# A change to a kernel

A Trainium2 kernel in raw Bass. Each change is traced through the code before it is run; then its result is given, and at the end why.

## The inputs

From the reference program:

~~~python
D_MODEL = 1024
BATCH = 1
SEQ = 128
DEPTH = 1
DEC_BATCH = 1
DEC_SEQ = 1024
PAST_LEN = 256
GRID_W = 64
MIX_WIDTH = D_MODEL
HG_WIDTH = MIX_WIDTH // 2
HG_HEAD_DIM = 128
HG_HEADS = HG_WIDTH // HG_HEAD_DIM
ATT_WIDTH = MIX_WIDTH - HG_WIDTH
HEAD_DIM = 64
N_HEADS = ATT_WIDTH // HEAD_DIM
N_KV_HEADS = 2
KV_WIDTH = N_KV_HEADS * HEAD_DIM
IN_WIDTH = 5 * HG_WIDTH + ATT_WIDTH + 2 * KV_WIDTH
D_FF = 128 * ((8 * D_MODEL // 3 + 127) // 128)
CHUNK = 16
Q_BLOCK = 128
ROPE_THETA = 10000.0
N_MOD = 9
ALPHA = (2.0 * DEPTH) ** 0.25
BETA = (8.0 * DEPTH) ** -0.25
LN_EPS = 1e-6
RMS_EPS = 1e-6
f32 = jnp.float32
kernel_name = "hymba_hgrn2_gqa_macaron_deepnorm_prefix_dit_step"
_drawn_inputs = setup_inputs
def setup_inputs(seed: int = 0) -> dict:
    key = jax.random.key(seed)
    ks = jax.random.split(key, 24)
    nrm = lambda k, shape, scale: scale * jax.random.normal(k, shape, f32)
    d = D_MODEL
    col_scale = jnp.ones((IN_WIDTH,), f32)
    col_scale = col_scale.at[HG_WIDTH:2 * HG_WIDTH].set(BETA).at[IN_WIDTH - KV_WIDTH:].set(BETA)
    return {
        "x_prompt": nrm(ks[0], (BATCH, SEQ, d), 1.0),
        "x_sample": nrm(ks[1], (DEC_BATCH, DEC_SEQ, d), 1.0),
        "cache_k": nrm(ks[2], (DEC_BATCH, DEPTH, PAST_LEN, N_KV_HEADS, HEAD_DIM), 1.0),
        "cache_v": nrm(ks[3], (DEC_BATCH, DEPTH, PAST_LEN, N_KV_HEADS, HEAD_DIM), 0.5),
        "state_hgrn_fwd": nrm(ks[4], (DEC_BATCH, DEPTH, HG_HEADS, HG_HEAD_DIM, HG_HEAD_DIM), 0.5),
        "state_hgrn_bwd": nrm(ks[5], (DEC_BATCH, DEPTH, HG_HEADS, HG_HEAD_DIM, HG_HEAD_DIM), 0.5),
        "c": nrm(ks[6], (DEC_BATCH, d), 1.0),
        "c_ctx": nrm(ks[7], (d,), 1.0),
        "w_mod": nrm(ks[8], (DEPTH, d, N_MOD * d), 0.5 * d ** -0.5),
        "b_mod": nrm(ks[9], (DEPTH, N_MOD * d), 0.02),
        "w_ffn1_in": nrm(ks[10], (DEPTH, d, 2 * D_FF), BETA * d ** -0.5),
        "w_ffn1_out": nrm(ks[11], (DEPTH, D_FF, d), BETA * D_FF ** -0.5),
        "w_ffn2_in": nrm(ks[12], (DEPTH, d, 2 * D_FF), BETA * d ** -0.5),
        "w_ffn2_out": nrm(ks[13], (DEPTH, D_FF, d), BETA * D_FF ** -0.5),
        "w_in": nrm(ks[14], (DEPTH, d, IN_WIDTH), d ** -0.5) * col_scale,
        "w_out": nrm(ks[15], (DEPTH, MIX_WIDTH, d), BETA * MIX_WIDTH ** -0.5),
        "q_norm_g": 1.0 + nrm(ks[16], (DEPTH, HEAD_DIM), 0.05),
        "k_norm_g": 1.0 + nrm(ks[17], (DEPTH, HEAD_DIM), 0.05),
        "hg_norm_g": 1.0 + nrm(ks[18], (DEPTH, HG_WIDTH), 0.05),
        "lb_logits_fwd": nrm(ks[19], (DEPTH + 1, HG_WIDTH), 0.5),
        "lb_logits_bwd": nrm(ks[20], (DEPTH + 1, HG_WIDTH), 0.5),
        "ln_g": 1.0 + nrm(ks[21], (DEPTH, 3, d), 0.05),
        "ln_b": nrm(ks[22], (DEPTH, 3, d), 0.02),
    }
def setup_inputs(seed=0):
    import zlib
    import numpy as np
    out = dict(_drawn_inputs(seed))
    spreads = {}
    factors = {'cache_k': 8.0,
     'cache_v': 8.0,
     'state_hgrn_fwd': 8.0,
     'state_hgrn_bwd': 8.0,
     'w_ffn1_in': 3.286,
     'w_ffn1_out': 3.288,
     'w_ffn2_in': 3.384,
     'w_ffn2_out': 3.376,
     'q_norm_g': 8.0,
     'hg_norm_g': 8.0}
    for name, (base, spread) in spreads.items():
        noise = np.random.default_rng([zlib.crc32(name.encode()), seed]).standard_normal(out[name].shape)
        drawn = base * np.exp(spread * noise) if base else spread * noise
        out[name] = __import__('jax').numpy.asarray(drawn.astype(out[name].dtype))
    for name, factor in factors.items():
        out[name] = (out[name] * factor).astype(out[name].dtype)
    return out
~~~

## The kernel

This version passes the check below. Parts that the changes do not touch are left out, as marked.

~~~python
from contextlib import ExitStack
import numpy as np
import concourse.bass as bass
from concourse import mybir
ALU = mybir.AluOpType
ACT = mybir.ActivationFunctionType
F32 = mybir.dt.float32
F16 = mybir.dt.float16
F32R = mybir.dt.float32r
I32 = mybir.dt.int32
AX_X = mybir.AxisListType.X
P = 128
D = 1024
# ... lines 14 to 16 left out
NT = TOK // P
CTX_T = N_LAT // P
CH = 384
NCH = TOK // CH
TPC = CH // P
FF = 2816
NB = FF // P
GB = 2
NG = NB // GB
# ... lines 26 to 44 left out
class Plan:
    def __init__(self, nc, base):
        self.nc, self.at = nc, base
    def __call__(self, name, shape, dt=F32):
        size = int(np.prod(shape[1:])) * (2 if dt == F16 else 4)
        t = self.nc.alloc_sbuf_tensor_at(name, shape, dt, offset=self.at)
        self.at += (size + 31) // 32 * 32
        assert self.at <= self.nc.sbuf_usable_end, (name, self.at, self.nc.sbuf_usable_end)
        return t
class Chain:
    def __init__(self, eng, sem):
        self.eng, self.sem, self.n = eng, sem, 0
    def __call__(self, ins):
        self.n += 1
        ins.then_inc(self.sem, 1)
        self.eng.wait_ge(self.sem, self.n)
class LoopChain(Chain):
    def begin(self, i, per, before=0):
        self.per, self.n, self.base = per, 0, i * per + before
    def __call__(self, ins):
        self.n += 1
        ins.then_inc(self.sem, 1)
        self.eng.wait_ge(self.sem, self.base + self.n)
    def end(self):
        assert self.n == self.per, self.n
def power_of_two(nc, link, bound, q, s):
    link(nc.vector.tensor_scalar(q.bitcast(I32), bound.bitcast(I32), EXPONENT, None, ALU.bitwise_and))
    link(nc.vector.tensor_scalar(q, q, TINY, FULL, ALU.max, ALU.mult))
    link(nc.vector.reciprocal(s, q))
def spread_max(nc, K, out, column):
    return nc.tensor.matmul(out, column.broadcast_to([P, P]), K.ident[:], start=True, stop=True)
def largest(nc, out, x):
    return nc.vector.tensor_reduce(out, x, AX_X, ALU.max, apply_absolute_value=True)
class Feed:
    def __init__(self, K, ctx, nc, tag, src, tmp, banks, scale_i, shift_i):
        self.K, self.nc, self.src, self.tmp, self.banks = K, nc, src, tmp, banks
        self.scale_i, self.shift_i = scale_i, shift_i
        sem = lambda n: K.semaphore(f"{tag}_{n}")
        self.turned, self.affine, self.hi, self.lo = sem("turned"), sem("affine"), sem("feed_hi"), sem("feed_lo")
    def turn(self, pe, wait_chunk):
        for c in range(NCH):
            wait_chunk(c)
            for k in range(KT):
                n = c * KT + k
                if n >= 4:
                    pe.wait_ge(self.affine, n - 3)
                for j in range(TPC):
                    t = c * TPC + j
                    last = self.nc.tensor.transpose(self.banks[n % 4][:, j * P:(j + 1) * P],
                                                    self.src[:, t, k * P:(k + 1) * P], self.K.ident[:])
                last.then_inc(self.turned, 1)
    def scale(self, act):
        K, nc = self.K, self.nc
        for c in range(NCH):
            for k in range(KT):
                n = c * KT + k
                act.wait_ge(self.turned, n + 1)
                if n >= 2:
                    act.wait_ge(self.lo, n - 1)
                cuts = [(0, CH, 0)] if c < NCH - 1 else [(0, CH - P, 0), (CH - P, CH, 1)]
                for a, b, v in cuts:
                    last = nc.scalar.activation(self.tmp[n % 2][:, a:b], self.banks[n % 4][:, a:b], ACT.Identity,
                                                bias=K.mod[:, self.shift_i * KT + k, v:v + 1],
                                                scale=K.mod[:, self.scale_i * KT + k, v:v + 1])
# ... lines 109 to 121 stand in the diff
        self.res_src, self.out_dst, self.gB, self.bB, self.xo = res_src, out_dst, gB, bB, xo
        sem = lambda n: K.semaphore(f"{tag}_{n}")
        self.gate = place(f"{tag}_gate_rows", [P, 2, D])
        self.xs = place(f"{tag}_residual", [P, D])
        self.st = place(f"{tag}_stats", [P, 2, 6])
        self.mv = place(f"{tag}_meanvar", [P, NT, 2])
        self.rs = place(f"{tag}_rstd", [P, NT])
        self.half = place(f"{tag}_minus_half", [P, 1])
        self.gates, self.rows = sem("gate_rows_loaded"), sem("ln_rows_loaded")
        self.res, self.res_used = sem("residual_loaded"), sem("residual_used")
        self.chain, self.bn, self.rstd, self.z = sem("norm_chain"), sem("bn_done"), sem("rstd_done"), sem("z_done")
        self.pool_chain, self.xo_done, self.stored = sem("pool_chain"), sem("xo_done"), sem("x_stored")
    def load(self, sp, affine_free):
        K = self.K
        for v in range(2):
            sp.dma_start(self.gate[:, v, :], K.mod_rows[v:v + 1, self.gate_i * D:(self.gate_i + 1) * D]
                         .broadcast_to([P, D])).then_inc(self.gates, 16)
        sp.dma_start(self.xs[:], self.res_src(0)).then_inc(self.res, 16)
        affine_free()
        sp.dma_start(self.gB, K.ln_g[self.ln_i:self.ln_i + 1, :].broadcast_to([P, D])).then_inc(self.rows, 16)
        sp.dma_start(self.bB, K.ln_b[self.ln_i:self.ln_i + 1, :].broadcast_to([P, D])).then_inc(self.rows, 16)
        for t in range(1, NT + 2):
            if t < NT:
                sp.wait_ge(self.res_used, t)
                sp.dma_start(self.xs[:], self.res_src(t)).then_inc(self.res, 16)
            if t >= 2:
                sp.wait_ge(self.xo_done, t - 1)
                sp.dma_start(self.out_dst(t - 2), self.xo).then_inc(self.stored, 16)
        sp.wait_ge(self.stored, 16 * NT)
    def start(self, dve):
        self.link = Chain(dve, self.chain)
    def sums(self, dve, t, Y, src=None, freed=None, inv=None):
        nc, v = self.nc, int(t == CTX_T)
        if t == 0:
            dve.wait_ge(self.gates, 32)
        if inv is None:
            ins = nc.vector.tensor_tensor(Y[:, t, :], Y[:, t, :] if src is None else src, self.gate[:, v, :], ALU.mult)
        else:
            ins = nc.vector.scalar_tensor_tensor(Y[:, t, :], src, inv, self.gate[:, v, :], ALU.mult, ALU.mult)
        if freed is not None:
            ins.then_inc(freed, 1)
            dve.wait_ge(freed, t + 1)
        else:
            self.link(ins)
        dve.wait_ge(self.res, 16 * (t + 1))
        nc.vector.scalar_tensor_tensor(Y[:, t, :], self.xs[:], ALPHA, Y[:, t, :], ALU.mult, ALU.add).then_inc(self.res_used, 1)
        dve.wait_ge(self.res_used, t + 1)
        if t:
            dve.wait_ge(self.bn, t)
        for h in range(2):
            self.link(nc.vector.bn_stats(self.st[:, h, :], Y[:, t, h * 512:(h + 1) * 512]))
        nc.vector.bn_aggr(self.mv[:, t, :], self.st[:]).then_inc(self.bn, 1)
    def unit(self, dve, t, Y):
        dve.wait_ge(self.bn, t + 1)
        dve.wait_ge(self.rstd, t + 1)
# ... lines 177 to 182 stand in the diff
            dve.wait_ge(self.stored, 16 * t)
        dve.wait_ge(self.z, t + 1)
        self.link(nc.vector.tensor_tensor(self.xo, Y[:, t, :], self.gB, ALU.mult))
        nc.vector.tensor_tensor(self.xo, self.xo, self.bB, ALU.add).then_inc(self.xo_done, 1)
    def pool(self, gp):
        nc = self.nc
        link = Chain(gp, self.pool_chain)
        link(nc.gpsimd.memset(self.half[:], -0.5))
        def rstd(t):
            gp.wait_ge(self.bn, t + 1)
            link(nc.gpsimd.tensor_scalar(self.rs[:, t:t + 1], self.mv[:, t, 1:2], EPS, None, ALU.add))
            nc.gpsimd.tensor_tensor(self.rs[:, t:t + 1], self.rs[:, t:t + 1], self.half[:], ALU.pow).then_inc(self.rstd, 1)
        for t in range(NT):
            rstd(t)
def modulation_phase(nc, K, place, banks):
    with ExitStack() as ctx:
        sem = lambda n: K.semaphore(f"mod_{n}")
        rows1 = place("param_rows_1", [P, P])
        rows2 = place("param_rows_2", [C_END - P, P])
        silu = place("silu_cond", [P, KT, 2])
        wbuf = [place(f"w_mod_{i}", [P, KT, D]) for i in range(2)]
        tmp = [place(f"mod_tmp_{i}", [P, CH]) for i in range(2)]
        bounce = place("mod_bounce", [P, 2, P])
        ncol = place("mod_scratch", [P, 16, 2])
        bounds = place("mod_bounds", [P, 8])
        feed = Feed(K, ctx, nc, "mod", K.Y, tmp, [banks[i] for i in range(4)], 1, 0)
        p_col, p_mod, p_spread = banks[4], banks[5], K.wide[3]
        rows_in, ident_ok, cols_t, cols_ok, silu_ok = (sem(n) for n in ("rows_in", "ident_ok", "cols_turned", "cols_ok", "silu_ok"))
        w_in = [sem("w_in_even"), sem("w_in_odd")]
        w_used, chain, mod_ok = (sem(n) for n in ("w_used", "chain", "mod_ok"))
        bound_ok, bound_in = sem("bounds_ready"), sem("bounds_spread")
        x_in, pool_chain, r_turned, r_ok, r_out = (sem(n) for n in ("x_in", "pool_chain", "rows_turned", "rows_ok", "rows_out"))
        w_mod = K.w_mod[0].rearrange("(k p) n -> p k n", p=P)
        block = ctx.enter_context(nc.Block())
        @block.sync
        def _(sp):
            vec = lambda a, n: a.rearrange("(j p) -> j p", p=P) if n else a
            sp.dma_start(rows1[C_BMOD:C_LNG, :], K.b_mod[0].rearrange("(j p) -> j p", p=P)).then_inc(rows_in, 16)
            sp.dma_start(rows1[C_LNG:C_LNB, :], K.ln_g.rearrange("l (j p) -> (l j) p", p=P)).then_inc(rows_in, 16)
            sp.dma_start(rows1[C_LNB:C_C, :], K.ln_b.rearrange("l (j p) -> (l j) p", p=P)).then_inc(rows_in, 16)
            sp.dma_start(rows1[C_C:C_CCTX, :], K.c[0].rearrange("(j p) -> j p", p=P)).then_inc(rows_in, 16)
            sp.dma_start(rows2[0:C_LBF - P, :], K.c_ctx.rearrange("(j p) -> j p", p=P)).then_inc(rows_in, 16)
            sp.dma_start(rows2[C_LBF - P:C_LBB - P, :], K.lb_f.rearrange("l (j p) -> (l j) p", p=P)).then_inc(rows_in, 16)
            sp.dma_start(rows2[C_LBB - P:C_HGN - P, :], K.lb_b.rearrange("l (j p) -> (l j) p", p=P)).then_inc(rows_in, 16)
            sp.dma_start(rows2[C_HGN - P:C_END - P, :], K.hg_g[0].rearrange("(j p) -> j p", p=P)).then_inc(rows_in, 16)
            for m in range(N_MOD):
                if m >= 2:
                    sp.wait_ge(w_used, m - 1)
                sp.dma_start(wbuf[m % 2][:], w_mod[:, :, m * D:(m + 1) * D]).then_inc(w_in[m % 2], 16)
                if m == 1:
                    for t in range(NT):
                        sp.dma_start(K.Y[:, t, :], K.x_rows(t)).then_inc(x_in, 16)
            for v in range(2):
                sp.wait_ge(r_ok, v + 1)
                sp.dma_start(K.mod_rows[v].rearrange("(j p) -> j p", p=P), bounce[0:72, v, :]).then_inc(r_out, 16)
            sp.wait_ge(r_out, 32)
        @block.gpsimd
        def _(gp):
            link = Chain(gp, pool_chain)
            link(nc.gpsimd.memset(K.ident[:], 0.0))
            nc.gpsimd.affine_select(out=K.ident[:], in_=K.ident[:], compare_op=ALU.not_equal, fill=1.0, base=0,
                                    pattern=[[-1, P]], channel_multiplier=1).then_inc(ident_ok, 1)
        @block.tensor
        def _(pe):
# ... lines 247 to 266 left out
            feed.turn(pe, lambda c: pe.wait_ge(x_in, 16 * NT) if c == 0 else None)
        @block.scalar
        def _(act):
# ... lines 270 to 276 left out
            feed.scale(act)
        @block.vector
        def _(dve):
# ... lines 280 to 286 left out
            link(largest(nc, bounds[:, 0:1], K.Y[:].rearrange("p t d -> p (t d)")))
# ... lines 288 to 327 left out
            for c in range(NCH):
                feed.rest(dve, c)
def ffn_phase(nc, K, place, banks, tag, w_in, w_out, res_src, out_dst, gate_i, ln_i, feed_i, unit_i):
    with ExitStack() as ctx:
        sem = lambda n: K.semaphore(f"{tag}_{n}")
        Y = K.Y
        win = [[place(f"{tag}_win_{s}_{x}", [P, 2, KT, P], F16) for x in ("hi", "lo")] for s in range(2)]
        raw_at = place.at
        wraw = [place(f"{tag}_win_raw_{s}", [P, 2, KT, P]) for s in range(2)]
        gB = nc.alloc_sbuf_tensor_at(f"{tag}_ln_g_rows", [P, D], F32, offset=raw_at)
        bB = nc.alloc_sbuf_tensor_at(f"{tag}_ln_b_rows", [P, D], F32, offset=raw_at + 4 * D)
        wout = [place(f"{tag}_wout_{x}", [P, GB, D], F16) for x in ("hi", "lo")]
        out_at = place.at
        oraw = [place(f"{tag}_wout_raw_{s}", [P, D]) for s in range(GB)]
        xo = nc.alloc_sbuf_tensor_at(f"{tag}_x_row", [P, D], F32, offset=out_at)
        hf = [place(f"{tag}_h_{x}", [P, GB, TOK]) for x in ("even", "odd")]
        h = [place(f"{tag}_h_{x}", [P, GB, TOK], F16) for x in ("hi", "lo")]
        sa = [place(f"{tag}_silu_{i}", [P, CH]) for i in range(2)]
        rmax, wmax, wq, ws, winv = (place(f"{tag}_win_{n}", [P, 2]) for n in ("row_max", "max", "unit", "scale", "inverse"))
        omax, oq, os_ = (place(f"{tag}_wout_{n}", [P, GB]) for n in ("max", "unit", "scale"))
        hmax = place(f"{tag}_h_max", [P, GB, NCH])
        hrow = place(f"{tag}_h_row_max", [P, GB])
        htop, hall, hq, hs = (place(f"{tag}_h_{n}", [P, 1]) for n in ("top", "all_max", "unit", "scale"))
        hfac = place(f"{tag}_h_factor", [P, GB])
        norm = Norm(K, ctx, nc, tag, place, ln_i, gate_i, res_src, out_dst, gB[:], bB[:], xo[:])
        feed = None
        if feed_i is not None:
            feed = Feed(K, ctx, nc, tag, Y, sa, banks[0:4], *feed_i)
        pa, pu, py = banks[0:2], banks[2:4], banks[4:7]
        h_all, w_all = banks[7][:, 0:P], [banks[7][:, P:2 * P], banks[7][:, 2 * P:3 * P]]
        raw_in = [sem("win_loaded_even"), sem("win_loaded_odd")]
        w_max, w_spread, w_scale, in_hi, in_lo = (sem(n) for n in ("win_max", "win_max_spread", "win_scaled", "win_hi", "win_lo"))
        out_in = [sem("wout_loaded_even"), sem("wout_loaded_odd")]
        o_scale, out_hi, out_lo = sem("wout_scaled"), sem("wout_hi"), sem("wout_lo")
        au, silu, hprod, h_hi, h_lo = sem("au_ready"), sem("silu_done"), sem("h_done"), sem("h_hi"), sem("h_lo")
        h_max, h_spread, h_scale = sem("h_max"), sem("h_max_spread"), sem("h_scaled")
        y_ready, y_added, chain = sem("y_ready"), sem("y_added"), sem("chain")
        wi_v = w_in[0].rearrange("(k p) (s n) -> p s k n", p=P, s=2)
        wo_v = w_out[0].rearrange("(b p) n -> p b n", p=P)
        block = ctx.enter_context(nc.Block())
        UPG = GB * NCH
        HPG = 2 * NT
        @block.sync
        def _(sp):
            def load_in(blk, par):
                for s in range(2):
                    sp.dma_start(wraw[par][:, s], wi_v[:, s, :, bass.ds(blk * P, P)]).then_inc(raw_in[par], 16)
            def load_out(blk, par):
                sp.dma_start(oraw[par][:], wo_v[:, bass.ds(blk, 1), :]).then_inc(out_in[par], 16)
            def group(i):
                sp.wait_ge(in_lo, i * GB + 2)
                load_in(i * GB + 3, 1)
                sp.wait_ge(in_lo, i * GB + 3)
                load_in(i * GB + 4, 0)
                sp.wait_ge(out_lo, i * GB + GB)
                for b in range(GB):
                    load_out(i * GB + (GB + b), b)
            load_in(0, 0)
            load_in(1, 1)
            for b in range(GB):
                load_out(b, b)
            sp.wait_ge(in_lo, 1)
            load_in(2, 0)
            group(0)
            with sp.Fori(1, NG - 2, 1) as i:
                group(i)
            sp.wait_ge(in_lo, NB - 2)
            load_in(NB - 1, 1)
            sp.wait_ge(out_lo, NB - GB)
            for b in range(GB):
                load_out(NB - GB + b, b)
            norm.load(sp, lambda: sp.wait_ge(in_lo, NB))
        @block.tensor
        def _(pe):
            def up(i, b, c):
                blk = i * GB + b
                u = i * UPG + (b * NCH + c)
                if c == 0:
                    pe.wait_ge(in_lo, blk + 1)
                pe.wait_ge(hprod, u + 1)
                s = (b * NCH + c) % 2
                for half, bank in ((0, pa[s]), (1, pu[s])):
                    n = 0
                    for k in range(KT):
                        for w, a in PASSES:
                            last = nc.tensor.matmul(bank[:, 0:CH], win[b][w][:, half, k, :],
                                                    K.A[a][:, k, c * CH:(c + 1) * CH],
                                                    start=(n == 0), stop=(n == 3 * KT - 1))
                            n += 1
                last.then_inc(au, 1)
            def spread_win(blk, par):
                pe.wait_ge(w_max, blk + 1)
                pe.wait_ge(w_scale, blk)
                spread_max(nc, K, w_all[par], rmax[:, par:par + 1]).then_inc(w_spread, 1)
            def spread_h(i, last=False):
                pe.wait_ge(h_max, i + 1)
                pe.wait_ge(w_scale, i * GB + (GB if last else GB + 1))
                spread_max(nc, K, h_all, htop[:]).then_inc(h_spread, 1)
            def down(i):
                pe.wait_ge(out_lo, i * GB + GB)
                for t in range(NT):
                    pe.wait_ge(h_lo, i * UPG + GB * (t // TPC + 1))
                    for half in range(2):
                        m = 2 * t + half
                        pe.wait_ge(y_added, i * HPG + m + 1)
                        n = 0
                        for b in range(GB):
                            for a, w in PASSES:
                                last = nc.tensor.matmul(py[m % 3], h[a][:, b, t * P:(t + 1) * P],
                                                        wout[w][:, b, half * 512:(half + 1) * 512],
                                                        start=(n == 0), stop=(n == 3 * GB - 1))
                                n += 1
                        last.then_inc(y_ready, 1)
            def group(i, first=False, last=False):
                up(i, 0, 0)
                if not first:
                    spread_h(i - 1)
                spread_win(i * GB + 1, 1)
                up(i, 0, 1)
                up(i, 0, 2)
                if not last:
                    if not first:
                        pe.wait_ge(h_scale, i)
                    pe.wait_ge(w_scale, i * GB + 2)
                    spread_win(i * GB + 2, 0)
                if not first:
                    down(i - 1)
                for c in range(NCH):
                    up(i, 1, c)
            pe.wait_ge(w_max, 1)
            spread_max(nc, K, w_all[0], rmax[:, 0:1]).then_inc(w_spread, 1)
            group(0, first=True)
            with pe.Fori(1, NG - 1, 1) as i:
                group(i)
            group(NG - 1, last=True)
            spread_h(NG - 1, last=True)
            down(NG - 1)
            if feed:
                feed.turn(pe, lambda c: pe.wait_ge(norm.z, TPC * (c + 1)))
        @block.scalar
        def _(act):
# ... lines 469 to 508 left out
            if feed:
                feed.scale(act)
        @block.vector
        def _(dve):
# ... lines 513 to 525 left out
            def win_lo(blk, par):
                dve.wait_ge(in_hi, blk + 1)
                nc.vector.scalar_tensor_tensor(win[par][1][:], wraw[par][:], ws[:, par:par + 1], win[par][0][:],
                                               ALU.mult, ALU.subtract).then_inc(in_lo, 1)
# ... lines 530 to 563 left out
            def hidden_lo(i, par):
                for c in range(NCH):
                    for b in range(GB):
                        at = slice(c * CH, (c + 1) * CH)
                        dve.wait_ge(h_hi, i * UPG + (c * GB + b + 1))
                        nc.vector.scalar_tensor_tensor(h[1][:, b, at], hf[par][:, b, at], hfac[:, b:b + 1], h[0][:, b, at],
                                                       ALU.mult, ALU.subtract).then_inc(h_lo, 1)
            def add(i, t, fresh=False):
                for half in range(2):
                    m = 2 * t + half
                    dst = Y[:, t, half * 512:(half + 1) * 512]
                    dve.wait_ge(y_ready, i * HPG + m + 1)
                    if fresh:
                        ins = nc.vector.tensor_scalar(dst, py[m % 3], hq[:], None, ALU.mult)
                    else:
                        ins = nc.vector.scalar_tensor_tensor(dst, py[m % 3], hq[:], dst, ALU.mult, ALU.add)
                    ins.then_inc(y_added, 1)
            def group(i, par, n, first=False, fresh=False, last=False):
                if not last:
                    win_max(i * GB + 2, 0, n + 1)
                if not first:
                    dve.wait_ge(h_lo, i * UPG - UPG)
                product(i, par, 0, 0)
                if not first:
                    hidden_scale(i - 1)
                win_scale(i * GB + 1, 1)
                if not first:
                    hidden_lo(i - 1, 1 - par)
                win_lo(i * GB + 1, 1)
                product(i, par, 0, 1)
                product(i, par, 0, 2)
                if not last:
                    win_scale(i * GB + 2, 0)
                if not first:
                    if not fresh:
                        dve.wait_ge(y_added, (i - 1) * HPG + 3)
                    for t in range(NT):
                        add(i - 1, t, fresh)
                if not last:
                    win_lo(i * GB + 2, 0)
                wout_scale(i)
                product(i, par, 1, 0)
                wout_lo(i)
                product(i, par, 1, 1)
                if not last:
                    win_max(i * GB + 3, 1, n + 1)
                product(i, par, 1, 2)
                hidden_max(i)
            link.begin(0, 0)
            win_max(0, 0, 0)
            win_max(1, 1, 0)
            win_scale(0, 0)
            win_lo(0, 0)
            group(0, 0, 0, first=True)
            link.at = link.n
            per = 24
            link.begin(1, per, link.at - per)
            group(1, 1, 1, fresh=True)
            link.end()
            with dve.Fori(2, NG - 1, 2) as i:
                link.begin(i, per, link.at - per)
                group(i, 0, i)
                link.end()
                link.begin(i + 1, per, link.at - per)
                group(i + 1, 1, i + 1)
                link.end()
            link.begin(NG - 1, per, link.at - per)
            group(NG - 1, 0, NG - 1, last=True)
            hidden_scale(NG - 1, last=True)
            hidden_lo(NG - 1, 0)
            norm.start(dve)
            for t in range(NT + 1):
                if t < NT:
                    add(NG - 1, t)
                    dve.wait_ge(y_added, (NG - 1) * HPG + 2 * t + 5)
# ... lines 639 to 647 stand in the diff
def qkv_phase(nc, K, place, banks):
    NH10 = NH + NKV
    with ExitStack() as ctx:
        sem = lambda n: K.semaphore(f"qkv_{n}")
        W = 256
        pieces = [5 * HGW + m * W for m in range((QW + 2 * KVW) // W)]
        NP = len(pieces)
        wraw = [place(f"qkv_w_raw_{m}", [P, KT, W]) for m in range(2)]
        w = [[place(f"qkv_w_{s}_{x}", [P, KT, W], F16) for x in ("hi", "lo")] for s in range(2)]
        rmax, wmax, wq, ws, winv = (place(f"qkv_w_{n}", [P, NP]) for n in ("row_max", "max", "unit", "scale", "inverse"))
        p_spread = banks[4:7]
        sq = [place(f"qkv_square_{i}", [P, NH10 * DH]) for i in range(2)]
        ra, rb = place("qkv_rope_a", [P, NH10 * DH]), place("qkv_rope_b", [P, NH10 * DH])
        g = place("qk_norm_rows", [P, 2, DH])
        tab = place("rope_tables", [P, 2, NT, DH])
        ss = place("qkv_square_sums", [P, NT, NH10])
        half = place("qkv_minus_half", [P, NH10])
        raw_in = [sem("w_loaded_even"), sem("w_loaded_odd")]
        hi, lo, acc, left = sem("w_hi"), sem("w_lo"), sem("accumulated"), sem("left_psum")
        w_max, w_spread, w_scale = sem("w_max"), sem("w_max_spread"), sem("w_scaled")
        consts, squared, summed, rstd, roped, chain, pchain, cached = (
            sem(n) for n in ("consts", "squared", "summed", "rstd", "roped", "chain", "pool_chain", "cache_stored"))
        wv = K.w_mix[0].rearrange("(k p) n -> p k n", p=P)
        block = ctx.enter_context(nc.Block())
        @block.sync
        def _(sp):
            def load(m):
                col = pieces[m]
                sp.dma_start(wraw[m % 2][:], wv[:, :, col:col + W]).then_inc(raw_in[m % 2], 16)
            load(0)
            load(1)
            sp.dma_start(g[:, 0, :], K.q_g.broadcast_to([P, DH])).then_inc(consts, 16)
            sp.dma_start(g[:, 1, :], K.k_g.broadcast_to([P, DH])).then_inc(consts, 16)
            for i in range(2):
                sp.dma_start(tab[:, i], K.rope[i].rearrange("(t p) d -> p t d", p=P)).then_inc(consts, 16)
            sp.wait_ge(lo, 1)
            load(2)
            sp.wait_ge(left, 3 * NT)
            sp.dma_start(K.new_v, K.V[:, CTX_T, :]).then_inc(cached, 16)
            sp.wait_ge(roped, NT)
            sp.dma_start(K.new_k, K.QK[:, CTX_T, QW:]).then_inc(cached, 16)
            sp.wait_ge(cached, 32)
        @block.tensor
        def _(pe):
            def bounce(m):
                pe.wait_ge(w_max, m + 1)
                spread_max(nc, K, p_spread[m][:, 0:P], rmax[:, m:m + 1]).then_inc(w_spread, 1)
            bounce(0)
            bounce(1)
            for m in range(NP):
                pe.wait_ge(lo, m + 1)
                for t in range(NT):
                    u = m * NT + t
                    if (m, t) == (0, 4):
                        pe.wait_ge(w_scale, 2)
                        bounce(2)
                    if u >= 4:
                        pe.wait_ge(left, u - 3)
                    n = 0
                    for k in range(KT):
                        for a, x in PASSES:
                            last = nc.tensor.matmul(banks[u % 4][:, 0:W], K.A[a][:, k, t * P:(t + 1) * P],
                                                    w[m % 2][x][:, k, :], start=(n == 0), stop=(n == 3 * KT - 1))
# ... lines 711 to 786 left out
def attention_phase(nc, K, place, banks):
    HPK = NH // NKV
    with ExitStack() as ctx:
        sem = lambda n: K.semaphore(f"att_{n}")
# ... lines 791 to 799 left out
        assert spare.at <= K.o_at + 4 * HGH * TOK
# ... lines 801 to 852 left out
        def needs_queries(cur):
            return cur is not None and cur["kv"] == 0
# ... lines 855 to 1012 left out
def hgrn_phase(nc, K, place, banks):
    with ExitStack() as ctx:
        sem = lambda n: K.semaphore(f"scan_{n}")
# ... lines 1016 to 1043 left out
        stored, chain, pchain = sem("states_stored"), sem("chain"), sem("pool_chain")
# ... lines 1045 to 1064 left out
        def after(d, c):
            if c == (LSC - 1, 0)[d]:
                return None
            if c == (NSC - 1, LSC)[d]:
                return fin[d][:]
            return S[:, c + (1, -1)[d], :]
        block = ctx.enter_context(nc.Block())
        @block.sync
        def _(sp):
# ... lines 1074 to 1076 left out
            def final(h):
                for d, dst in enumerate((K.new_f, K.new_b)):
                    sp.dma_start(dst[bass.ds(h, 1)].rearrange("o k v -> (o k) v"), fin[d][:]).then_inc(stored, 16)
            def load(h, b):
                sp.dma_start(raw[:, b], wv[:, :, COLS[b] + h * P:COLS[b] + (h + 1) * P]).then_inc(raw_in, 16)
# ... lines 1082 to 1086 left out
            for b in range(NBLK):
                load(0, b)
            initial(0)
            spread_max(0)
            for b in range(NBLK):
                sp.wait_ge(w_lo, b + 2)
                load(1, b)
            spread_max(1)
            for h in range(HGH):
                if h + 2 < HGH:
                    for b in range(NBLK):
                        sp.wait_ge(w_lo, (h + 1) * NBLK + b + 2)
                        load(h + 2, b)
# ... lines 1100 to 1106 left out
            sp.wait_ge(stored, HGH * 32 + 32)
# ... lines 1108 to 1127 left out
        def _(pe):
# ... lines 1129 to 1154 left out
            def scan_round(h, d, r, nxt):
# ... lines 1156 to 1158 left out
                gaps = fill[3 * d + r] if nxt is not None else [(), (), ()]
# ... lines 1160 to 1200 left out
            def scan_head(h, nxt):
# ... lines 1202 to 1208 left out
                if nxt is not None:
# ... lines 1210 to 1218 left out
        def _(act):
# ... lines 1220 to 1269 left out
            def scan_head(h, nxt):
                some = lambda f, *a: f(nxt, *a) if nxt is not None else None
# ... lines 1272 to 1317 left out
        def _(dve):
            for s, credit in ((w_lo, 1), (am_s, 1), (st_s, 2), (o_s, 2), (oe_s, 1), (u_s, 1), (stored, 32), (v_ok, 1)):
# ... lines 1320 to 1394 left out
            def states(h, d, r, js):
                for j in js:
# ... lines 1397 to 1399 left out
                    for c in range(CPT) if d == 0 else range(CPT - 1, -1, -1):
                        n = t * CPT + c
                        if after(d, n) is not None:
                            link(nc.vector.scalar_tensor_tensor(after(d, n), before(d, n), sc[d][:, 1, n:n + 1],
                                                                ub[p % 2][:, c * P:(c + 1) * P], ALU.mult, ALU.add))
                    dve.sem_inc(st_s, 1)
            def norm(h):
# ... lines 1407 to 1415 left out
            def scan_head(h, nxt, more=False):
                some = lambda f, *a: f(nxt, *a) if nxt is not None else None
# ... lines 1418 to 1423 left out
                dve.wait_ge(stored, h * 32 + 32)
# ... lines 1425 to 1456 left out
                norm(h)
# ... lines 1458 to 1478 left out
def mix_out_phase(nc, K, place, banks):
    with ExitStack() as ctx:
        sem = lambda n: K.semaphore(f"mixout_{n}")
        Y = K.Y
# ... lines 1483 to 1487 left out
        gB, bB, xo = (place(f"mixout_{n}", [P, D]) for n in ("ln_g_rows", "ln_b_rows", "x_row"))
        norm = Norm(K, ctx, nc, "mixout", place, 1, 5, K.x1_rows, K.x2_rows, gB[:], bB[:], xo[:])
        feed = Feed(K, ctx, nc, "mixout", Y, tmp, banks[0:4], 7, 6)
        py = K.wide[2:4]
# ... lines 1492 to 1498 left out
        def _(sp):
            sp.dma_start(raw[:], wv).then_inc(raw_in, 16)
            norm.load(sp, lambda: None)
        @block.tensor
        def _(pe):
            pe.wait_ge(o_max, 1)
            spread_max(nc, K, banks[0][:, 0:P], otop[:]).then_inc(o_spread, 1)
            for t in range(NT):
                if t >= 2:
                    pe.wait_ge(y_taken, t - 1)
                n = 0
                for k in range(KT):
                    if t == 0:
                        pe.wait_ge(w_lo, k + 1)
                        pe.wait_ge(o_lo, k + 1)
                    for a, w in PASSES:
                        for half in range(2):
                            last = nc.tensor.matmul(py[t % 2][:, half * 512:(half + 1) * 512],
                                                    K.A[a][:, k, t * P:(t + 1) * P], wo[w][:, k, half * 512:(half + 1) * 512],
                                                    start=(n == 0), stop=(n == 3 * KT - 1))
                        n += 1
                last.then_inc(y_ready, 1)
            feed.turn(pe, lambda c: pe.wait_ge(norm.z, TPC * (c + 1)))
        @block.scalar
        def _(act):
            act.wait_ge(w_scale, 1)
            for k in range(KT):
                nc.scalar.activation(wo[0][:, k, :], raw[:, k, :], ACT.Copy, scale=ws[:, k:k + 1]).then_inc(w_hi, 1)
            act.wait_ge(o_scale, 1)
            for k in range(KT):
                nc.scalar.activation(K.A[0][:, k, :], K.O[:, k, :], ACT.Copy, scale=ofac[:, k:k + 1]).then_inc(o_hi, 1)
            feed.scale(act)
        @block.vector
        def _(dve):
            link = Chain(dve, chain)
            link(largest(nc, omax[:], K.O[:]))
            dve.wait_ge(raw_in, 16)
            link(largest(nc, wmax[:], raw[:]))
            link(nc.vector.tensor_scalar(wq[:].bitcast(I32), wmax[:].bitcast(I32), EXPONENT, None, ALU.bitwise_and))
            link(nc.vector.tensor_scalar(wq[:], wq[:], TINY, FULL, ALU.max, ALU.mult))
            nc.vector.reciprocal(ws[:], wq[:]).then_inc(w_scale, 1)
            link(nc.vector.tensor_tensor(omax[:], omax[:], wq[:], ALU.mult))
            nc.vector.tensor_reduce(otop[:], omax[:], AX_X, ALU.max).then_inc(o_max, 1)
            def w_rest(k):
                dve.wait_ge(w_hi, k + 1)
                nc.vector.scalar_tensor_tensor(wo[1][:, k, :], raw[:, k, :], ws[:, k:k + 1], wo[0][:, k, :],
                                               ALU.mult, ALU.subtract).then_inc(w_lo, 1)
            for k in range(KT // 2):
                w_rest(k)
            dve.wait_ge(o_spread, 1)
            link(nc.vector.tensor_reduce(oall[:], banks[0][:, 0:P], AX_X, ALU.max))
            power_of_two(nc, link, oall[:], oq[:], os_[:])
            nc.vector.tensor_scalar(ofac[:], wq[:], os_[:], None, ALU.mult).then_inc(o_scale, 1)
            for k in range(KT // 2, KT):
                w_rest(k)
            dve.wait_ge(o_scale, 1)
            for k in range(KT):
                dve.wait_ge(o_hi, k + 1)
                nc.vector.scalar_tensor_tensor(K.A[1][:, k, :], K.O[:, k, :], ofac[:, k:k + 1], K.A[0][:, k, :],
                                               ALU.mult, ALU.subtract).then_inc(o_lo, 1)
            norm.start(dve)
            dve.wait_ge(o_lo, KT)
            for t in range(NT + 1):
                if t < NT:
                    dve.wait_ge(y_ready, t + 1)
# ... lines 1564 to 1569 stand in the diff
        def _(gp):
            norm.pool(gp)
def rope_tables(np):
    half = DH // 2
    inv = 10000.0 ** (-np.arange(0, half, 2, dtype=np.float32) / half)
    n = np.arange(N_LAT)
    row = (n // GRID_W).astype(np.float32)[:, None] * inv
    col = (n % GRID_W).astype(np.float32)[:, None] * inv
    cos = np.concatenate([np.cos(row), np.cos(row), np.cos(col), np.cos(col)], 1)
    sin = np.concatenate([-np.sin(row), np.sin(row), -np.sin(col), np.sin(col)], 1)
    tab = np.stack([np.concatenate([cos, np.ones((N_CTX, DH))]), np.concatenate([sin, np.zeros((N_CTX, DH))])])
    return tab.astype(np.float32)
class Kernel:
    def semaphore(self, name):
        self.held.append(self.nc.alloc_semaphore(name))
        return self.held[-1]
    def clear_semaphores(self):
        self.nc.clear_and_free_semaphores(self.held)
        self.nc.all_engine_barrier()
        self.held = []
def program(nc, K):
    K.nc, K.held = nc, []
    place = Plan(nc, (nc.sbuf_base + 63) // 64 * 64)
    K.ident = place("ident", [P, P])
    K.mod = place("mod_cols", [P, 72, 2])
    K.cols = place("param_cols", [P, C_END])
    K.lbd = place("lb_logit_difference", [P, 2, HGH])
    K.unit_a = place("act_units", [P, 3])
    K.A = [place("act_hi", [P, KT, TOK], F16), place("act_lo", [P, KT, TOK], F16)]
    K.o_at = place.at
    K.Y = place("Y", [P, NT, D])
    phase = place.at
    mix = Plan(nc, K.o_at)
    K.O = mix("mix_out_T", [P, KT, TOK])
    mix_at = mix.at
    K.QK = mix("qk_rows", [P, NT, QW + KVW])
    K.V = mix("v_rows", [P, NT, KVW])
    att_at = mix.at
    K.scan_links = 91
    with ExitStack() as ctx:
        psum = ctx.enter_context(nc.psum_tensor("psum", [P, 4096], F32))
        K.score_banks = psum[:, 0:2560]
        K.wide = [psum[:, 1024 * i:1024 * (i + 1)] for i in range(4)]
        banks = [psum[:, 512 * i:512 * (i + 1)] for i in range(8)]
        K.mod_rows = nc.dram_tensor("mod_rows", (2, N_MOD * D), F32).ap()
        K.spread = nc.dram_tensor("partition_maxima", (8, P), F32).ap()
        x1 = nc.dram_tensor("x_after_1", (TOK, D), F32).ap()
        x2 = nc.dram_tensor("x_after_2", (TOK, D), F32).ap()
        K.x_rows = lambda t: K.x_sample[0, t * P:(t + 1) * P, :] if t < CTX_T else K.x_prompt[0]
        K.x1_rows = lambda t: x1[t * P:(t + 1) * P, :]
        K.x2_rows = lambda t: x2[t * P:(t + 1) * P, :]
        y_rows = lambda t: K.y_sample[0, t * P:(t + 1) * P, :] if t < CTX_T else K.y_prompt[0]
        modulation_phase(nc, K, Plan(nc, phase), banks)
        ffn_phase(nc, K, Plan(nc, phase), banks, "ffn1", K.w1_in, K.w1_out, K.x_rows, K.x1_rows, 2, 0, (4, 3), 0)
        qkv_phase(nc, K, Plan(nc, att_at), banks)
        attention_phase(nc, K, Plan(nc, att_at), banks)
        K.clear_semaphores()
        hgrn_phase(nc, K, Plan(nc, mix_at), banks)
        mix_out_phase(nc, K, Plan(nc, phase), banks)
        ffn_phase(nc, K, Plan(nc, phase), banks, "ffn2", K.w2_in, K.w2_out, K.x2_rows, y_rows, 8, 2, None, 2)
_INS = {"x_prompt": "x_prompt", "x_sample": "x_sample", "cache_k": "cache_k", "cache_v": "cache_v",
        "state_f": "state_hgrn_fwd", "state_b": "state_hgrn_bwd", "c": "c", "c_ctx": "c_ctx",
# ... lines 1632 to 1660 left out
~~~

## The check

Each version is built for the chip and then run in the instruction-level simulator with its race detector on. The run must end, and the outputs must be finite and agree with the reference within bounds. A version can fail by a data race, a semaphore race, a deadlock, NaN or inf, wrong values, a read of memory that it has not written, or a refusal by the build. The simulator fills memory that was never written with NaN and refuses most reads of bytes that still belong to an earlier tile.

## Change 1, to the kernel above

~~~diff
--- before.py
+++ after.py
@@ -109,13 +109,15 @@
                 last.then_inc(self.affine, 1)
                 act.wait_ge(self.affine, n + 1)
                 nc.scalar.activation(K.A[0][:, k, c * CH:(c + 1) * CH], self.tmp[n % 2][:], ACT.Copy).then_inc(self.hi, 1)
-    def rest(self, dve, c):
+    def rest(self, dve, c, after=None):
         K, nc = self.K, self.nc
         for k in range(KT):
             n = c * KT + k
             dve.wait_ge(self.hi, n + 1)
             nc.vector.tensor_tensor(K.A[1][:, k, c * CH:(c + 1) * CH], self.tmp[n % 2][:],
                                     K.A[0][:, k, c * CH:(c + 1) * CH], ALU.subtract).then_inc(self.lo, 1)
+            if after is not None:
+                after(c, k)
 class Norm:
     def __init__(self, K, ctx, nc, tag, place, ln_i, gate_i, res_src, out_dst, gB, bB, xo):
         self.K, self.nc, self.ln_i, self.gate_i = K, nc, ln_i, gate_i
@@ -177,6 +179,8 @@
         nc = self.nc
         nc.vector.tensor_scalar(Y[:, t, :], Y[:, t, :], self.mv[:, t, 0:1], self.rs[:, t:t + 1],
                                 ALU.subtract, ALU.mult).then_inc(self.z, 1)
+    def finish(self, dve, t, Y):
+        nc = self.nc
         if t == 0:
             dve.wait_ge(self.rows, 32)
         else:
@@ -639,9 +643,12 @@
                     norm.sums(dve, t, Y)
                 if t >= 1:
                     norm.unit(dve, t - 1, Y)
+                    if not feed:
+                        norm.finish(dve, t - 1, Y)
             if feed:
+                at = {2: 0, 5: 1, 7: 2}
                 for c in range(NCH):
-                    feed.rest(dve, c)
+                    feed.rest(dve, c, lambda c, k: norm.finish(dve, c * TPC + at[k], Y) if k in at else None)
         @block.gpsimd
         def _(gp):
             norm.pool(gp)
@@ -1564,6 +1571,7 @@
                     norm.sums(dve, t, Y, src=py[t % 2], freed=y_taken, inv=oq[:])
                 if t >= 1:
                     norm.unit(dve, t - 1, Y)
+                    norm.finish(dve, t - 1, Y)
             for c in range(NCH):
                 feed.rest(dve, c)
         @block.gpsimd
~~~

### Trace

1. The diff, hunk by hunk.
- `Feed.rest` gains `after=None`, called as `after(c, k)` after each `self.lo` increment. It touches no buffer itself.
- `Norm.unit` now ends at the `self.z` increment. The tail (wait on `rows` or `stored`, wait on `z`, multiply into `xo`, add with `xo_done`) becomes `finish`.
- In ffn, `finish` follows `unit` only when `not feed`. With a feed it is called from `feed.rest` at k = 2, 5, 7 for tile `c * TPC + at[k]`.
- In mix_out, `finish` directly follows `unit`.

2. Which phases change behaviour? modulation_phase calls `feed.rest(dve, c)` with `after` None, so its stream is as before. mix_out and ffn2 (feed_i None) issue `unit` and then `finish` back to back, the same instructions in the same order. Only ffn1, built with feed_i `(4, 3)`, gets a new order.

3. Sizes and coverage. CH = 384 and TPC = 3. The tokens are 1024 + 128 = 1152, so NT = 9 and NCH = 3. With `at = {2: 0, 5: 1, 7: 2}`, c = 0 gives tiles 0, 1, 2, c = 1 gives 3, 4, 5, and c = 2 gives 6, 7, 8. Each tile is finished once, in ascending order, so `xo_done` would reach 9 and the `stored` thresholds 16*t still match. The lambda's own `c, k` parameters shadow the loop variable, so there is no late-binding error.

4. Does anything need `xo_done` before the sums have ended? On SP, `load` first issues the gate rows and `res_src(0)`, so `res` reaches 16. Then `affine_free()` waits for `in_lo` >= NB, which win_lo of the last group supplies before the norm loop begins. The two row loads follow. Next comes `for t in range(1, NT + 2)`:
- t = 1: wait `res_used` >= 1, load row tile 1, `res` reaches 32. The store branch is skipped.
- t = 2: wait `res_used` >= 2, load row tile 2, `res` reaches 48. Then `sp.wait_ge(self.xo_done, t - 1)`, i.e. `xo_done` >= 1.
- t = 3: only after that wait would `res_src(3)` be issued, bringing `res` to 64.

5. DVE in ffn1, same trips:
- t = 0: `sums(0)` waits `res` >= 16, then `res_used` becomes 1.
- t = 1: `sums(1)` waits 32, `res_used` becomes 2, `unit(0)` gives z = 1.
- t = 2: `sums(2)` waits 48, met by SP's t = 2 load. `res_used` becomes 3, and `unit(1)` gives z = 2.
- t = 3: `add(NG - 1, 3)`, then `sums(3)` runs its gate multiply and reaches `dve.wait_ge(self.res, 16 * (t + 1))`, i.e. 64.
The only increment of `xo_done` is the last line of `finish`. In ffn1 the first `finish` is tile 0 at c = 0, k = 2 of `feed.rest`, after the whole `for t in range(NT + 1)` loop. DVE stands inside that loop at t = 3.

6. Could some other engine break the wait? `res` is incremented only by SP's two `self.xs` loads in `load`, and the fourth load sits behind the `xo_done` wait in SP's stream. Pool's `rstd` waits on `bn`, which stops at 3, and touches neither semaphore. PE reaches `feed.turn` once `norm.z` >= 3 is needed. z = 3 comes from `unit(2)`, in trip t = 3 after `sums(3)`, so z stays at 2. ACT's `feed.scale` waits for `turned`. Neither feeds SP or DVE. The cycle is SP on `xo_done` >= 1, DVE on `res` >= 64. Before the edit, `unit(0)` carried the tail in trip t = 1, so `xo_done` was 1 before `sums(3)`.

7. The remaining places, briefly. `rows` >= 32 has its loads ahead of SP's stall. `link` in `finish` is `self.link`, set by `norm.start`. Later `finish` reads of `Y[:, t, :]` would share reads with PE's transposes, and nothing printed in ffn1 writes Y after `unit`, so no new hazard is seen. Operand kinds are those of the old tail, so engine rules are not at issue.

8. Weighing. The stall is a fixed function of program order on SP and DVE, independent of DMA or engine timing, and comes in ffn1 before any of the relocated instructions execute. Modulation, ahead of it, is unchanged. No data race or wrong value can be met earlier from this edit. The forecast is a deadlock in ffn1's normalisation at tile 3.

Verdict before the run: it deadlocks (chance of passing: 2 in 100).

### Result

The version deadlocked.

~~~text
DeadlockException: Deadlock detected!
simulate(): machine quiescent with 34 timeline(s) still parked — deadlock:
  core 0 I-1227: parked on SemWait { wait: SyncWait { sync_type: semaphore, id: 130, ant_name: Some("ffn1_xo_done"), wait_mode: sem_ge_imm, wait_value: Some(1), wait_reg: None }, receive_overhead_ns: 0 }
  core 0 I-2616: parked on SemWait { wait: SyncWait { sync_type: semaphore, id: 157, ant_name: Some("ffn1_y_added"), wait_mode: sem_ge_imm, wait_value: Some(192), wait_reg: None }, receive_overhead_ns: 29 }
  core 0 I-2976: parked on SemWait { wait: SyncWait { sync_type: semaphore, id: 132, ant_name: Some("ffn1_turned"), wait_mode: sem_ge_imm, wait_value: Some(1), wait_reg: None }, receive_overhead_ns: 8 }
[cut]
~~~

## Trying a fix

Steps 4 to 6 found it: `ffn1_xo_done` parked at 1 is SP's store wait before the fourth residual load. A repair must let ffn1's loads run ahead of its stores, while ffn2 and mix_out, which still finish inside the sums loop, keep the old interleaving.

~~~diff
--- before.py
+++ after.py
@@ -134,5 +134,5 @@
         self.chain, self.bn, self.rstd, self.z = sem("norm_chain"), sem("bn_done"), sem("rstd_done"), sem("z_done")
         self.pool_chain, self.xo_done, self.stored = sem("pool_chain"), sem("xo_done"), sem("x_stored")
-    def load(self, sp, affine_free):
+    def load(self, sp, affine_free, lag=2):
         K = self.K
         for v in range(2):
@@ -143,11 +143,11 @@
         sp.dma_start(self.gB, K.ln_g[self.ln_i:self.ln_i + 1, :].broadcast_to([P, D])).then_inc(self.rows, 16)
         sp.dma_start(self.bB, K.ln_b[self.ln_i:self.ln_i + 1, :].broadcast_to([P, D])).then_inc(self.rows, 16)
-        for t in range(1, NT + 2):
+        for t in range(1, NT + lag):
             if t < NT:
                 sp.wait_ge(self.res_used, t)
                 sp.dma_start(self.xs[:], self.res_src(t)).then_inc(self.res, 16)
-            if t >= 2:
-                sp.wait_ge(self.xo_done, t - 1)
-                sp.dma_start(self.out_dst(t - 2), self.xo).then_inc(self.stored, 16)
+            if t >= lag:
+                sp.wait_ge(self.xo_done, t - lag + 1)
+                sp.dma_start(self.out_dst(t - lag), self.xo).then_inc(self.stored, 16)
         sp.wait_ge(self.stored, 16 * NT)
     def start(self, dve):
@@ -401,5 +401,5 @@
             for b in range(GB):
                 load_out(NB - GB + b, b)
-            norm.load(sp, lambda: sp.wait_ge(in_lo, NB))
+            norm.load(sp, lambda: sp.wait_ge(in_lo, NB), NT if feed else 2)
         @block.tensor
         def _(pe):
~~~

With `lag` = 9, SP issues residual loads 1 to 8 and then stores 0 to 8, so `sums(3)` gets its 64 and each store still waits for its `xo_done`. With `lag` = 2 the old stream is unchanged. The remaining risk is the moved `finish`: it waits on `z` long after later increments. Those come from DVE in order, as do the unwaited `lo` increments, and nothing printed rewrites Y. This weighs little. Chance of passing: 90 in 100.

The patched version passed the check.

The pass confirms that the cycle is gone and that the relocated `finish` calls ran to the end with correct values; the patched version was not run on a chip. It cures the fault: ffn1's stores now stand behind all residual loads in SP's stream. That gives up no overlap that the change left, since the first `xo_done` in ffn1 already comes after `sums(8)`. The other two uses keep `lag=2`, and no other printed place needs mending.

## Why change 1 failed

The deciding rule comes from the code: each engine runs its own stream in order, so a wait also holds back everything queued behind it. Before the change the tail of tile t - 1 ran in trip t of the DVE loop, two trips before the residual row behind the store's wait was wanted (tile 0's tail in trip 1, row 3 in trip 3). The Trainium skill's "Debugging Trainium Hangs" lists unsatisfiable waits as a cause of hangs, so a chip would hang too (not run).

The trace in hindsight. The forecast of a deadlock was right, and by the real cause. Steps 4 and 5 decided it.

Step 6 has a false statement, "PE reaches `feed.turn`". PE is still inside `down(NG - 1)`, parked on `y_added` >= 192 at m = 11 (10 * 18 + 11 + 1). The DVE had added eight halves of the last group, which with a credit of 3 makes 191. The credit is set in left-out lines, but it agrees with the DVE's own printed wait for 2 * t + 5 after each `add`.

Its "Neither feeds SP or DVE" is also too broad: PE raises `y_ready` for the DVE's `add`, and `feed.scale` on ACT raises `hi` for `feed.rest`, though neither raises `xo_done` or `res`. These errors do not touch the cycle. The `turned` >= 1 wait in the message confirms that no transpose group had finished.

The other counts hold on recount: NT 9, NCH 3, tiles 0 to 8 covered once, `bn` at 3 and z at 2. The coverage of `at` and the unchanged order in mix_out and ffn2 were not reached in the failing run; the patched version ran through them and passed.

To carry over. When a block that raises a semaphore is moved past a loop, find each wait on that semaphore in the other streams and check whether an operation queued behind that wait feeds the loop. Here the store's wait stood ahead of the next residual load.
